# Attention prologue: key residuals split group by group, with the tensor engine's start-up waits and the bias and weight loads rearranged

A Trainium2 kernel in raw Bass, reviewed for correctness before it was run.

## The reference

~~~python
import math
import jax, jax.numpy as jnp
from jax import lax
import numpy as np
D_MODEL = 1024
BATCH = 1
SEQ = 512
DEPTH = 1
DEC_BATCH = 1
DEC_SEQ = 2048
PAST_LEN = 128
MIX_WIDTH = D_MODEL
FOURIER_WIDTH = D_MODEL // 2
N_FOURIER_GROUPS = 4
FOURIER_GROUP = FOURIER_WIDTH // N_FOURIER_GROUPS
HEAD_DIM = 64
N_HEADS = (MIX_WIDTH - FOURIER_WIDTH) // HEAD_DIM
N_KV_HEADS = 2
Q_PER_KV = N_HEADS // N_KV_HEADS
ATTN_WIDTH = N_HEADS * HEAD_DIM
KV_WIDTH = N_KV_HEADS * HEAD_DIM
IN_WIDTH = FOURIER_WIDTH + ATTN_WIDTH + 2 * KV_WIDTH
WINDOW = 128
BLOCK = 128
D_FF = 4 * D_MODEL
LN_EPS = 1e-5
DEEPNORM_ALPHA = (2.0 * DEPTH) ** 0.25
DEEPNORM_BETA = (8.0 * DEPTH) ** -0.25
NEG_BIG = -1e30
kernel_name = 'hymba_fnet_swa_alibi_deepnorm_encoder'
def layer_norm(x, g, b):
    xf = x.astype(jnp.float32)
    mu = jnp.mean(xf, axis=-1, keepdims=True)
    var = jnp.mean(jnp.square(xf - mu), axis=-1, keepdims=True)
    y = (xf - mu) * lax.rsqrt(var + LN_EPS) * g.astype(jnp.float32) + b.astype(jnp.float32)
    return y.astype(x.dtype)
def alibi_slopes():
    h = jnp.arange(N_HEADS, dtype=jnp.float32)
    return jnp.exp2(-8.0 * (h + 1.0) / N_HEADS)
def fourier_mix(u, w_fourier):
    B, S, _ = u.shape
    ug = u.reshape(B, S, N_FOURIER_GROUPS, FOURIER_GROUP).astype(jnp.float32)
    f = jnp.real(jnp.fft.fft2(ug, axes=(1, 3), norm='ortho')).astype(u.dtype)
    out = jnp.einsum('bsgc,gcd->bsgd', f, w_fourier)
    return out.reshape(B, S, FOURIER_WIDTH)
def windowed_attention(q, k, v, sink_logits):
    B, S, _ = q.shape
    nb = S // BLOCK
    qb = q.reshape(B, nb, BLOCK, N_KV_HEADS, Q_PER_KV, HEAD_DIM)
    def band(t):
        t = t.reshape(B, S, N_KV_HEADS, HEAD_DIM)
        tp = jnp.pad(t, ((0, 0), (WINDOW, WINDOW), (0, 0), (0, 0)))
        tp = tp.reshape(B, nb + 2, BLOCK, N_KV_HEADS, HEAD_DIM)
        return jnp.concatenate([tp[:, :-2], tp[:, 1:-1], tp[:, 2:]], axis=2)
    kb = band(k)
    vb = band(v)
    scale = 1.0 / math.sqrt(HEAD_DIM)
    scores = jnp.einsum('bnqkgd,bnskd->bnkgqs', qb, kb,
                        preferred_element_type=jnp.float32) * scale
    qi = jnp.arange(BLOCK)
    si = jnp.arange(3 * BLOCK)
    rel = si[None, :] - WINDOW - qi[:, None]
    dist = jnp.abs(rel).astype(jnp.float32)
    key_pos = jnp.arange(nb)[:, None] * BLOCK + si[None, :] - WINDOW
    valid = (jnp.abs(rel) <= WINDOW)[None, :, :] & ((key_pos >= 0) & (key_pos < S))[:, None, :]
    slopes = alibi_slopes().reshape(N_KV_HEADS, Q_PER_KV)
    scores = scores - slopes[:, :, None, None] * dist
    scores = jnp.where(valid[None, :, None, None], scores, NEG_BIG)
    sink = sink_logits.astype(jnp.float32).reshape(N_KV_HEADS, Q_PER_KV)[None, None, :, :, None, None]
    m = jnp.maximum(jnp.max(scores, axis=-1, keepdims=True), sink)
    p = jnp.exp(scores - m)
    denom = jnp.sum(p, axis=-1, keepdims=True) + jnp.exp(sink - m)
    probs = (p / denom).astype(v.dtype)
    out = jnp.einsum('bnkgqs,bnskd->bnqkgd', probs, vb)
    return out.reshape(B, S, ATTN_WIDTH)
def encoder_layer(x, w_in, w_fourier, sink_logits, w_out, ln_mix_g, ln_mix_b,
                  w_ff1, w_ff2, ln_ffn_g, ln_ffn_b):
    proj = x @ w_in
    c1 = FOURIER_WIDTH
    c2 = c1 + ATTN_WIDTH
    c3 = c2 + KV_WIDTH
    u = proj[..., :c1]
    q = proj[..., c1:c2]
    k = proj[..., c2:c3]
    v = proj[..., c3:]
    heads = jnp.concatenate([fourier_mix(u, w_fourier),
                             windowed_attention(q, k, v, sink_logits)], axis=-1)
    x = layer_norm(DEEPNORM_ALPHA * x + heads @ w_out, ln_mix_g, ln_mix_b)
    h = jnp.square(jax.nn.relu(x @ w_ff1))
    x = layer_norm(DEEPNORM_ALPHA * x + h @ w_ff2, ln_ffn_g, ln_ffn_b)
    return x
def trunk(x, ln_emb_g, ln_emb_b, w_in, w_fourier, sink_logits, w_out, ln_mix_g, ln_mix_b,
          w_ff1, w_ff2, ln_ffn_g, ln_ffn_b):
    x = layer_norm(x, ln_emb_g, ln_emb_b)
    for l in range(DEPTH):
        x = encoder_layer(x, w_in[l], w_fourier[l], sink_logits[l], w_out[l],
                          ln_mix_g[l], ln_mix_b[l], w_ff1[l], w_ff2[l],
                          ln_ffn_g[l], ln_ffn_b[l])
    return x
def setup_inputs(seed: int = 0) -> dict:
    key = jax.random.key(seed)
    ks = jax.random.split(key, 16)
    f32 = jnp.float32
    nrm = lambda k, shape, s: jax.random.normal(k, shape, f32) * s
    return {
        'x_prompt': nrm(ks[0], (BATCH, SEQ, D_MODEL), 1.0),
        'x_sample': nrm(ks[1], (DEC_BATCH, DEC_SEQ, D_MODEL), 1.0),
        'ln_emb_g': 1.0 + nrm(ks[2], (D_MODEL,), 0.02),
        'ln_emb_b': nrm(ks[3], (D_MODEL,), 0.02),
        'w_in': nrm(ks[4], (DEPTH, D_MODEL, IN_WIDTH), D_MODEL ** -0.5),
        'w_fourier': nrm(ks[5], (DEPTH, N_FOURIER_GROUPS, FOURIER_GROUP, FOURIER_GROUP), FOURIER_GROUP ** -0.5),
        'sink_logits': nrm(ks[6], (DEPTH, N_HEADS), 0.5),
        'w_out': nrm(ks[7], (DEPTH, MIX_WIDTH, D_MODEL), DEEPNORM_BETA * MIX_WIDTH ** -0.5),
        'ln_mix_g': 1.0 + nrm(ks[8], (DEPTH, D_MODEL), 0.02),
        'ln_mix_b': nrm(ks[9], (DEPTH, D_MODEL), 0.02),
        'w_ff1': nrm(ks[10], (DEPTH, D_MODEL, D_FF), D_MODEL ** -0.5),
        'w_ff2': nrm(ks[11], (DEPTH, D_FF, D_MODEL), DEEPNORM_BETA * D_FF ** -0.5),
        'ln_ffn_g': 1.0 + nrm(ks[12], (DEPTH, D_MODEL), 0.02),
        'ln_ffn_b': nrm(ks[13], (DEPTH, D_MODEL), 0.02),
    }
def reference(x_prompt, x_sample, ln_emb_g, ln_emb_b, w_in, w_fourier, sink_logits, w_out,
              ln_mix_g, ln_mix_b, w_ff1, w_ff2, ln_ffn_g, ln_ffn_b):
    y_prompt = trunk(x_prompt, ln_emb_g, ln_emb_b, w_in, w_fourier, sink_logits, w_out,
                     ln_mix_g, ln_mix_b, w_ff1, w_ff2, ln_ffn_g, ln_ffn_b)
    y_sample = trunk(x_sample, ln_emb_g, ln_emb_b, w_in, w_fourier, sink_logits, w_out,
                     ln_mix_g, ln_mix_b, w_ff1, w_ff2, ln_ffn_g, ln_ffn_b)
    return (y_prompt, y_sample)
_drawn_inputs = setup_inputs
def setup_inputs(seed=0):
    import zlib
    import numpy as np
    out = dict(_drawn_inputs(seed))
    spreads = {}
    factors = {'ln_emb_b': 2.796,
     'sink_logits': 8.0,
     'ln_mix_g': 7.653,
     'ln_mix_b': 7.287,
     'ln_ffn_g': 8.284,
     'ln_ffn_b': 7.924}
    for name, (base, spread) in spreads.items():
        noise = np.random.default_rng([zlib.crc32(name.encode()), seed]).standard_normal(out[name].shape)
        drawn = base * np.exp(spread * noise) if base else spread * noise
        out[name] = __import__('jax').numpy.asarray(drawn.astype(out[name].dtype))
    for name, factor in factors.items():
        out[name] = (out[name] * factor).astype(out[name].dtype)
    return out
~~~

## The kernel before

This version passed the check below.

Parts that the change does not touch are left out, as marked.

~~~python
import itertools
import math
from contextlib import ExitStack
import numpy as np
import concourse.bass as bass
from concourse import mybir
F32 = mybir.dt.float32
F32R = mybir.dt.float32r
ACT = mybir.ActivationFunctionType
ALU = mybir.AluOpType
P = 128
D = 1024
KT = D // P
SEQS = ((0, 512), (512, 2048))
TOK = sum(s for _, s in SEQS)
GRP = 512
NG = TOK // GRP
TPG = GRP // P
NT = TOK // P
FOUR = 512
NFG = 4
FOURIER_HALF = P // 2
HD = 64
NH = 8
NKV = 2
QPK = NH // NKV
IN_W = FOUR + NH * HD + 2 * NKV * HD
KROW = NH * HD
VROW = KROW + NKV * HD
FROW = VROW + NKV * HD
UNITS = IN_W // P
FF = 4 * D
EPS = 1e-5
ALPHA = 2.0 ** 0.25
QSCALE = -1.0 / math.sqrt(HD)
BIG = 1e30
UP_GROUPS = ((0, 512), (1024, 384), (1792, 384))
UP_ORDER = (("P1", "A11", "B11"), ("P6", "S2", "T2"), ("P2", "A12", "B21"), ("P5", "S1", "T1"), ("P7", "S3", "T3"),
            ("P4", "A22", "T4"), ("P3", "S4", "B22"))
DOWN_ORDER = (("P1", "A11", "B11"), ("P6", "S2", "T2"), ("P2", "A12", "B21"), ("P7", "S3", "T3"), ("P5", "S1", "T1"),
              ("P4", "A22", "T4"), ("P3", "S4", "B22"))
H_ORDER = ("A11", "A12", "A22", "S1", "S2", "S3", "S4")
T_ORDER = ("T1", "T3", "T4", "T2")
X_SLOT = {b: j for j, (_, _, b) in enumerate(UP_ORDER)}
# ... lines 45 to 56 left out
class Phase:
# ... lines 58 to 64 left out
    def sb(self, name, shape, dt=F32):
        return self.ctx.enter_context(self.nc.sbuf_tensor(f"{self.phase}_{name}", shape, dt))
    def ps(self, name, shape):
        return self.ctx.enter_context(self.nc.psum_tensor(f"{self.phase}_{name}", shape, F32))
    def sem(self, name):
        self.used.append(self.nc.alloc_semaphore(f"{self.phase}_{name}"))
# ... lines 71 to 73 left out
def embed_project(nc, held, x, ln_g, ln_b, w_in, ident, ident_d, xn_d, proj_d, w2_d, t_d, w1_d, ws_d, k_raw, place, load_mixing,
                  load_short_unit, load_sine_unit, load_table, stage_st, short_parts):
    FC = 3 * P
    REST = IN_W - FC
    with ExitStack() as ctx:
# ... lines 79 to 86 left out
        xg = [xg_own, shared[:, TPG * D:(TPG + 1) * D]]
        xt_hi = al.sb("xt_hi", [P, KT, GRP], F32R)
        xt_lo = al.sb("xt_lo", [P, KT, GRP], F32R)
        stage = al.sb("stage", [P, 4, GRP])
        stats = al.sb("stats", [P, TPG, 2, 6])
        mv = al.sb("mv", [P, TPG, 2])
# ... lines 93 to 100 left out
        WR = len(w_rest)
# ... lines 102 to 116 left out
        PLAIN = FROW - FC
# ... lines 118 to 126 left out
        def _(sp):
# ... lines 128 to 153 left out
            def load_up(p):
                sp.wait_ge(t_st[p], 2 * (NG - 1) * 16 + 16)
                sp.dma_start(quad[:, p, :, :], w1_d[p * P:(p + 1) * P, :].rearrange("p (b c) -> p b c", b=4)
                             ).then_inc(quad_ld[p], 16)
            def store_up(p):
                sp.wait_ge(quad_done, 4 * (NG - 1) + p + 1)
                to = ws_d[p * P:(p + 1) * P, :].rearrange("p (l h c) -> p l h c", l=2, h=2)
                for h in range(2):
                    sp.dma_start(to[:, :, 1 - h, :], quad[:, p, 2 * h:2 * h + 2, :]).then_inc(t_st[p], 16)
            def body(g, more, first=False):
                for j in range(TPG):
                    sp.wait_ge(xn_ready, g * TPG + j + 1)
                    sp.dma_start(xn_d[bass.ds(g * GRP + j * P, P), :], x_nrm[:, j, :]).then_inc(xn_st[j], 16)
                if more:
                    load_quad(g, 0)
# ... lines 169 to 178 left out
                for i in (1, 0, *range(2, UNITS)):
                    m = rows[i]
                    if i:
                        sp.wait_ge(stage_done, g * UNITS + UNITS + i + 1)
                        sp.sem_inc(passed, 1)
                    sp.dma_start(proj_d[m * P:(m + 1) * P, bass.ds(g * GRP, GRP)], stage[:, i % 4, :]
                                 ).then_inc(stage_st[i % 4], 16)
                    if not more and i == 3:
# ... lines 187 to 192 left out
                    if not more and i == 5:
                        sp.wait_ge(stage_st[0], 16 * (uses(0) * (NG - 1) + 2))
                        sp.wait_ge(short_folded, 1)
                        load_sine_unit(sp)
# ... lines 197 to 204 left out
            body(0, True, True)
            with sp.Fori(1, NG - 1) as g:
                body(g, True)
            body(NG - 1, False)
            for s in range(2):
                sp.wait_ge(t_st[s], 16 * (2 * (NG - 1) + 3))
            for j in range(TPG):
                sp.wait_ge(xn_st[j], 16 * (NG + 1))
        @block.gpsimd
        def _(pool):
            def load_x(g):
                for j in range(TPG):
                    pool.wait_ge(x_free, (g - 1) * TPG + j + 1)
                    pool.dma_start(x_in[:, j, :], x[bass.ds(g * GRP + j * P, P), :]).then_inc(x_ld[j], 16)
            def inverse_std_of(j):
                pool.wait_ge(stats_done, j + 1)
# ... lines 221 to 232 left out
            for j in range(TPG):
                inverse_std_of(j)
            with pool.Fori(1, NG) as g:
                load_x(g)
                inverse_std(g)
        @block.vector
        def _(dve):
# ... lines 240 to 299 left out
            def up_sums(p):
                b = quad[:, p, :, :]
                dve.wait_ge(quad_ld[p], 16 * (2 * (NG - 1) + 1))
                dve.tensor_tensor(b[:, 2, :], b[:, 3, :], b[:, 2, :], ALU.add)
                dve.drain()
# ... lines 305 to 325 left out
            dve.drain()
            with dve.Fori(1, NG) as g:
                moments(g)
                dve.wait_ge(rstd_done, g + TPG)
# ... lines 330 to 336 left out
            for p in range(2):
                up_sums(p)
            dve.wait_ge(turned, KT * (NG + 1))
            for j in range(TPG):
                dve.wait_ge(xn_st[j], 16 * (NG + 1))
            for i, (raw, hi, lo) in enumerate(first_tables):
                if i == 2:
                    for p in range(2):
                        dve.wait_ge(t_st[p], 16 * (2 * (NG - 1) + 3))
                dve.wait_ge(t_raw_ld[i], 16)
                dve.tensor_copy(hi, raw)
# ... lines 348 to 355 left out
        def _(act):
# ... lines 357 to 391 left out
            body(0, True)
            with act.Fori(1, NG) as g:
                body(g, False)
        @block.tensor
        def _(pe):
# ... lines 397 to 430 left out
            body(0, True)
            with pe.Fori(1, NG) as g:
                body(g, False)
def half_sums(u, n, op):
# ... lines 435 to 468 left out
def fourier(nc, held, proj_d, mixing, ident, u_short, sine_folds, short_table, tables, raw_tables, t_ld, folding, heads_d, stage_st,
            out_st, load_keys_values, load_queries):
    SHORT, LONG = (size for _, size in SEQS)
    ODD, HALF = 512, LONG // 8
    COUNT, WIDE, STEP = even_columns(LONG)
    EVEN = COUNT * STEP
# ... lines 475 to 477 left out
    COS_AT = (0, EVEN + ODD)
    SIN_AT = (EVEN + 2 * ODD, EVEN)
# ... lines 480 to 482 left out
    N = len(units)
    LEFT_ROW = (HD, 0, HD + 32, 32)
    BY_ACT, BY_DVE = range(0, 5), (0, 5, 6)
    ENDS = {0: 0, 3: 2, 4: 3, 5: 4, 6: 5}
    with ExitStack() as ctx:
# ... lines 488 to 507 left out
        U_LD = {"sine0": 32, "sine1": 32, "left_short": 64, "left": 64, "cosine0": 16, "cosine1": 16}
# ... lines 509 to 514 left out
        def stores(slot):
            return 16 * (len(range(slot, UNITS, 4)) * NG + 1)
        def folds(n):
            if n == 1:
# ... lines 519 to 825 left out
                    pe.matmul(bank[:, b + 2, 0:ODD], mix[:, g, i % 2, :], y_long[:, g, EVEN:], start=True, stop=True
                              ).then_inc(mixed_long, 1)
            turn(0)
            for n in range(N):
                sums(n, 0)
                if n + 1 < N:
                    turn(n + 1)
                if n == 1:
                    make_mix()
                sums(n, 1)
                if n == 5:
                    mix_short()
            mix_long()
def attend(nc, held, bias_d, ident, operands, load_queries, heads_d, fourier_st, ot_st, load_w_out, load_first_heads):
    AHEAD = {"scores": 6, "bias": 5, "exp": 4, "turn": 3, "high": 2, "rest": 1, "values": 0}
    NB = NT
    PT_BANK = (0, 1, 2, 0, 1, 2, 0, 1)
    PT_BACK = (2, 2, 5, 3, 3, 3, 3, 3)
    with ExitStack() as ctx:
        al = Phase(nc, ctx, "c", held)
        k_raw, vt_raw, q_raw, snk, k_ld, v_ld, q_ld, snk_in = operands
        bias = al.sb("bias", [P, NH, 3 * P])
        ka = al.sb("ka", [P, NKV, TOK], F32R)
        kb = al.sb("kb", [P, NKV, TOK], F32R)
        v_rows = al.sb("v_rows", [P, NB, NKV, HD])
        qs = al.sb("qs", [P, 2, NH, P], F32R)
        prob = al.sb("prob", [P, 4, 3 * P])
        neg_sink = al.sb("neg_sink", [P, 2, NH])[:, 0, :]
        nmax = al.sb("nmax", [P, 2, NH])
        esink = al.sb("esink", [P, 2, NH])
        esum = al.sb("esum", [P, 2, NH])
        den = al.sb("den", [P, 2, NH])
        rden = al.sb("rden", [P, 2, NH])
        p_t = al.sb("p_t", [P, 4, 3 * P])
        o_nrm = al.sb("o_nrm", [P, 2, NH, HD])
        ot = al.sb("ot", [P, 2, 4, P])
        sc = al.ps("sc", [P, 2, 512])
        pt = al.ps("pt", [P, 3, 512])
        tr = al.ps("tr", [P, 4, P])
        pv = al.ps("pv", [P, 2, NH, HD])
        bias_in = al.sem("bias_in")
        k_rounded, k_split = al.sem("k_rounded"), al.sem("k_split")
        v_turned = al.sem("v_turned")
        v_done = al.sem("v_done")
        q_rounded, q_split = al.sem("q_rounded"), al.sem("q_split")
        sc_done, biased, exp_done = al.sem("sc_done"), al.sem("biased"), al.sem("exp_done")
        pt_done, p_t_done = al.sem("pt_done"), al.sem("p_t_done")
        pv_done, sink_arg, sink_exp = al.sem("pv_done"), al.sem("sink_arg"), al.sem("sink_exp")
        o_nrm_done = al.sem("o_nrm_done")
        tr_done, ot_done = al.sem("tr_done"), al.sem("ot_done")
        block = al.block()
        FIRST, MID, LAST = (1, 2), (0, 1, 2), (0, 1)
        firsts = [t // P for t, _ in SEQS]
        lasts = [(t + s) // P - 1 for t, s in SEQS]
        def window(b):
            return FIRST if b in firsts else LAST if b in lasts else MID
        def blocks(eng, body):
            b = 0
            while b < NB:
                run = 0
                while b and b + run + 1 < NB and window(b + run) == MID and window(b + run + 1) == MID:
                    run += 1
                if run >= 4:
                    pairs = run // 2
                    with eng.Fori(0, pairs) as i:
                        for j in range(2):
                            body(i * 2 + (b + j), (b + j) % 2, MID, MID)
                    b += 2 * pairs
                else:
                    body(b, b % 2, window(b), window(b + 1) if b + 1 < NB else None)
                    b += 1
        def wait(eng, sem, count):
            if not isinstance(count, int) or count > 0:
                eng.wait_ge(sem, count)
        def at(stage, b, s, h, kbs, nxt):
            h += AHEAD[stage]
            if h >= NH:
                return (b + 1, 1 - s, h - NH, nxt) if nxt else None
            return (b, s, h, kbs) if h >= 0 else None
        def steps(eng, step, before):
            for h in range(-AHEAD["scores"], 0):
                step(0, 0, h, window(0), window(1))
            def body(b, s, kbs, nxt):
                for h in range(NH):
                    before(b, s, h, nxt)
                    step(b, s, h, kbs, nxt)
            blocks(eng, body)
        def v_bank(i):
            return pt[:, i, :] if i < 3 else sc[:, i - 3, :]
        def turned_v(i):
            return v_bank(i).rearrange("p (b v d) -> p b v d", v=NKV, d=HD)
        passed, passed_pool, passed_dve = al.sem("passed"), al.sem("passed_pool"), al.sem("passed_dve")
        heads_v = heads_d[FOUR:, :].rearrange("(k p) t -> p k t", p=P)
        @block.sync
        def _(sp):
            sp.dma_start(bias[:], bias_d).then_inc(bias_in, 16)
            load_w_out(sp)
            def store(b, s, kbs, nxt):
                sp.wait_ge(ot_done, b + 1)
                sp.sem_inc(passed, 1)
                sp.dma_start(heads_v[:, :, bass.ds(b * P, P)], ot[:, s, :, :]).then_inc(ot_st[s], 16)
            blocks(sp, store)
        @block.gpsimd
        def _(pool):
            def load_q(b, s):
                wait(pool, q_split, b - 1)
                load_queries(pool, b, s)
            def round_q(b, s):
                wait(pool, sc_done, (b - 1) * NH)
                pool.sem_inc(passed_pool, 1)
                pool.wait_ge(q_ld[s], (b - s) * 16 + 32)
                pool.sem_inc(passed_pool, 1)
                pool.tensor_copy(qs[:, s, :, :], q_raw[:, s, :, :]).then_inc(q_rounded, 1)
            round_q(0, 0)
            round_q(1, 1)
            def body(b, s, kbs, nxt):
                if not isinstance(b, int) or b + 2 < NB:
                    load_q(b + 2, s)
                if not isinstance(b, int) or b + 2 < NB:
                    round_q(b + 2, s)
            blocks(pool, body)
            pool.wait_ge(fourier_st, 16)
            pool.wait_ge(ot_st[0], 16 * 3)
            load_first_heads(pool)
        @block.vector
        def _(dve):
            dve.wait_ge(snk_in, 16)
            dve.tensor_scalar(neg_sink[:], snk[:], -1.0, None, ALU.mult)
            for g in range(NG):
                tok = slice(g * GRP, (g + 1) * GRP)
                dve.wait_ge(k_rounded, g + 1)
                dve.tensor_tensor(kb[:, :, tok], k_raw[:, :, tok], ka[:, :, tok].bitcast(F32), ALU.subtract
                                  ).then_inc(k_split, 1)
            def rest_q(b, s):
                dve.wait_ge(q_rounded, b + 1)
                dve.tensor_tensor(qs[HD:P, s, :, :], q_raw[HD:P, s, :, :], qs[HD:P, s, :, :].bitcast(F32),
                                  ALU.subtract).then_inc(q_split, 1)
            def add_bias(b, s, h, kbs):
                w = len(kbs) * P
                wait(dve, pt_done, b * NH + h - 3)
                dve.wait_ge(sc_done, b * NH + h + 1)
                dve.sem_inc(passed_dve, 1)
                dve.tensor_tensor_reduce(prob[:, h % 4, 0:w], sc[:, h % 2, 0:w],
                                         bias[:, h, kbs[0] * P:kbs[0] * P + w], 1.0, neg_sink[:, h:h + 1],
                                         ALU.add, ALU.min, nmax[:, s, h:h + 1]).then_inc(biased, 1)
            def denominators(b, s):
                dve.wait_ge(sink_exp, b + 1)
                dve.tensor_tensor(den[:, s, :], esum[:, s, :], esink[:, s, :], ALU.add)
                dve.drain()
                dve.reciprocal(rden[:, s, :], den[:, s, :])
                dve.drain()
            def normalise(b, s):
                wait(dve, tr_done, b - 1)
                if isinstance(b, int) and b == 0:
                    dve.wait_ge(fourier_st, 16)
                dve.wait_ge(pv_done, b * NH + NH)
                dve.tensor_tensor(o_nrm[:, s, :, :], pv[:, s, :, :],
                                  rden[:, s, :].unsqueeze(2).to_broadcast([P, NH, HD]), ALU.mult
                                  ).then_inc(o_nrm_done, 1)
            def sink_minus_max(b, s):
                dve.drain()
                dve.tensor_tensor(esink[:, s, :], nmax[:, s, :], neg_sink[:], ALU.subtract
                                  ).then_inc(sink_arg, 1)
            def step(b, s, h, kbs, nxt):
                if (now := at("bias", b, s, h, kbs, nxt)):
                    add_bias(*now)
            def before(b, s, h, nxt):
                later = not (isinstance(b, int) and b == 0)
                if h == 0 and nxt:
                    rest_q(b + 1, 1 - s)
                if h == 1 and later:
                    normalise(b - 1, 1 - s)
                if h == 3:
                    sink_minus_max(b, s)
                if h == 5:
                    denominators(b, s)
            dve.drain()
            dve.wait_ge(bias_in, 16)
            rest_q(0, 0)
            steps(dve, step, before)
            normalise(NB - 1, (NB - 1) % 2)
        @block.scalar
        def _(act):
            for g in range(NG):
                tok = slice(g * GRP, (g + 1) * GRP)
                act.wait_ge(k_ld[g], 32)
                act.copy(ka[:, :, tok], k_raw[:, :, tok]).then_inc(k_rounded, 1)
            for i in range(NG):
                act.wait_ge(v_turned, i + 1)
                act.copy(v_rows[:, i * TPG:(i + 1) * TPG, :, :], turned_v(i)).then_inc(v_done, 1)
            def exponentials(b, s, h, kbs):
                w = len(kbs) * P
                act.wait_ge(biased, b * NH + h + 1)
                act.activation(prob[:, h % 4, 0:w], prob[:, h % 4, 0:w], ACT.Exp, bias=nmax[:, s, h:h + 1],
                               scale=-1.0, accum_out=esum[:, s, h:h + 1]).then_inc(exp_done, 1)
            def high_p(b, s, h, kbs):
                w = len(kbs) * P
                wait(act, pv_done, b * NH + h - 3)
                act.wait_ge(pt_done, b * NH + h + 1)
                act.copy(p_t[:, h % 4, 0:w], pt[:, PT_BANK[h], 0:w]).then_inc(p_t_done, 1)
            def sinks(b, s):
                act.wait_ge(sink_arg, b + 1)
                act.activation(esink[:, s, :], esink[:, s, :], ACT.Exp).then_inc(sink_exp, 1)
            def outputs(b, s):
                act.wait_ge(tr_done, b + 1)
                wait(act, ot_st[s], (b - s) * 8)
                act.copy(ot[:, s, :, :], tr[:]).then_inc(ot_done, 1)
            def step(b, s, h, kbs, nxt):
                for stage, work in (("exp", exponentials), ("high", high_p)):
                    if (now := at(stage, b, s, h, kbs, nxt)):
                        work(*now)
            def before(b, s, h, nxt):
                later = not (isinstance(b, int) and b == 0)
                if h == 4:
                    sinks(b, s)
                if h == 6 and later:
                    outputs(b - 1, 1 - s)
            steps(act, step, before)
            outputs(NB - 1, (NB - 1) % 2)
        @block.tensor
        def _(pe):
            def scores(b, s, h, kbs):
                w = len(kbs) * P
                wait(pe, biased, b * NH + h - 1)
                if h == 0:
                    pe.wait_ge(q_split, b + 1)
                out, keys = sc[:, h % 2, 0:w], bass.ds((b + (kbs[0] - 1)) * P, w)
                pe.matmul(out, qs[:, s, h, :], kb[:, h // QPK, keys], start=True, stop=False)
                pe.matmul(out, qs[:, s, h, :], ka[:, h // QPK, keys], start=False, stop=True
                          ).then_inc(sc_done, 1)
            def turn(b, s, h, kbs):
                wait(pe, p_t_done, b * NH + (h - PT_BACK[h] + 1))
                pe.wait_ge(exp_done, b * NH + h + 1)
                for i in range(len(kbs)):
                    mm = pe.transpose(pt[:, PT_BANK[h], i * P:(i + 1) * P], prob[:, h % 4, i * P:(i + 1) * P],
                                      ident[:])
                mm.then_inc(pt_done, 1)
            def values(b, s, h, kbs):
                if h == 0:
                    wait(pe, o_nrm_done, b - 1)
                pe.wait_ge(p_t_done, b * NH + h + 1)
                for i, kb_ in enumerate(kbs):
                    mm = pe.matmul(pv[:, s, h, :], p_t[:, h % 4, i * P:(i + 1) * P],
                                   v_rows[:, bass.ds(b + (kb_ - 1), 1), h // QPK, :], start=i == 0,
                                   stop=i == len(kbs) - 1)
                mm.then_inc(pv_done, 1)
            def outputs(b, s):
                wait(pe, ot_done, b)
                pe.wait_ge(o_nrm_done, b + 1)
                flat = o_nrm[:, s, :, :].rearrange("p h d -> p (h d)")
                for i in range(4):
                    mm = pe.transpose(tr[:, i, :], flat[:, i * P:(i + 1) * P], ident[:])
                mm.then_inc(tr_done, 1)
            pe.wait_ge(v_ld, 16)
            for i in range(NG):
                for j in range(TPG):
                    tok = slice((i * TPG + j) * P, (i * TPG + j + 1) * P)
                    mm = pe.transpose(v_bank(i)[:, j * P:(j + 1) * P], vt_raw[:, tok], ident[:])
                mm.then_inc(v_turned, 1)
            keep_busy(pe, tr[:].rearrange("p i t -> p (i t)"), ident[:], vt_raw[:, 0:512], 3)
            pe.wait_ge(k_split, NG)
            pe.wait_ge(v_done, NG)
            def step(b, s, h, kbs, nxt):
                for stage, work in (("scores", scores), ("turn", turn), ("values", values)):
                    if (now := at(stage, b, s, h, kbs, nxt)):
                        work(*now)
            def before(b, s, h, nxt):
                if h == 5 and not (isinstance(b, int) and b == 0):
                    outputs(b - 1, 1 - s)
            steps(pe, step, before)
            outputs(NB - 1, (NB - 1) % 2)
def fourier_channels(g):
    c = list(range(FOURIER_HALF))
    if g >= 2:
        c[0], c[32] = c[32], c[0]
    return c
def fourier_columns():
    cos = [g * P + c for g in range(NFG) for c in fourier_channels(g)]
    sin = [g * P + (P - c if c else P // 2) for g in range(NFG) for c in fourier_channels(g)]
    return cos + sin
def even_columns(n):
    wide = min(n // 4 + 2, 258)
    return (1, wide, 144) if n == 512 else (2, wide, 272)
def shape_constants():
    out = {"ident": np.eye(P, dtype=np.float32)}
    turn = 2 * np.pi * (np.outer(np.arange(P), np.arange(P)) % P) / P
    cos, sin = np.cos(turn), np.sin(turn)
    chan = np.zeros((P, NFG, 2, P))
    for g in range(NFG):
        c = np.array(fourier_channels(g))
        ends = c == 0
        from_cos = np.where(ends, (cos[:, [0]] + cos[:, [P // 2]]) / 2, cos[:, c])
        for mirrored in range(2):
            from_sin = np.where(ends, (cos[:, [0]] - cos[:, [P // 2]]) / 2, sin[:, c] * (1 if mirrored else -1))
            chan[:, g, mirrored, :] = np.concatenate([from_sin, from_cos] if g % 2 else [from_cos, from_sin], 1)
    out["chan"] = chan / math.sqrt(P)
    for i, (_, n) in enumerate(SEQS):
        q, (count, wide, step) = n // 4, even_columns(n)
        s = np.arange(1, q + 1)[:, None]
        even, odd = np.zeros(count * step, int), 2 * np.arange(q) + 1
        for chunk in range(count):
            even[chunk * step:chunk * step + wide] = 2 * (chunk * wide + np.arange(wide))
        used = np.arange(count * step) % step < wide
        half_row = np.where(s == q, 0.5, 1.0) / math.sqrt(n)
        def arg(t):
            return 2 * np.pi * (s * t[None, :] % n) / n
        out[f"table{i}"] = np.concatenate([np.cos(arg(even)) * (used & (even <= n // 2)), np.sin(arg(odd)),
                                           np.cos(arg(odd)), np.sin(arg(even)) * (used & (even < n // 2))], 1) * half_row
    rel = np.arange(3 * P)[None, :] - P - np.arange(P)[:, None]
    slope = 2.0 ** (-8.0 * (np.arange(NH) + 1) / NH)
    dist = np.abs(rel)
    out["bias"] = np.where(dist[:, None, :] <= P, slope[None, :, None] * dist[:, None, :], BIG)
    return {k: v.astype(np.float32) for k, v in out.items()}
def mix_rows(n):
    g, q, half = pair_of(n // 2)[0], pair_of(n // 2)[1], n % 2
    tok0 = UP_GROUPS[g][0] + half * UP_GROUPS[g][1] + q * P
    return slice(tok0, tok0 + P)
def mix_out(nc, held, xn_d, heads_d, ln_g, ln_b, ident, place, place2, w_ld, x1_d, xb_d, first_tiles, ot_st, mixed_st,
            load_x_first, load_w_first):
    with ExitStack() as ctx:
        al = Phase(nc, ctx, "d", held)
        gain, shift, b12 = place2[:, 0:D], place2[:, D:2 * D], place2[:, 2 * D:2 * D + 4 * P]
        yg = place2[:, 2 * D + 4 * P:4 * D + 4 * P].rearrange("p (s c) -> p s c", s=2)
        w_hi = al.sb("w_hi", [P, KT, D], F32R)
        w_lo = al.sb("w_lo", [P, KT, D], F32R)
        h_raw, xn, h_ld, xn_ld = first_tiles
        h_hi = al.sb("h_hi", [P, 2, KT, P], F32R)
        h_lo = al.sb("h_lo", [P, 2, KT, P], F32R)
        y = al.sb("y", [P, 2, D])
        x1 = al.sb("x1", [P, 2, D])
        mixed = place[:, KT * D - 2 * 7 * 4 * P:].rearrange("p (s j c) -> p s j c", s=2, j=7)
        eps = al.sb("eps", [P, 1])
        mhalf = al.sb("mhalf", [P, 1])
        stats = al.sb("stats", [P, 2, 2, 6])
        mv = al.sb("mv", [P, 2, 2])
        var_eps = al.sb("var_eps", [P, 2])
        rstd = al.sb("rstd", [P, 2])
        mix = al.ps("mix", [P, 2, 2, 512])
        turn = al.ps("turn", [P, 2, 2, 512])
        const_in, const_set = al.sem("const_in"), al.sem("const_set")
        w_hi_done, w_split = al.sem("w_hi_done"), al.sem("w_split")
        h_hi_done, h_split = al.sem("h_hi_done"), al.sem("h_split")
        mix_done, y_done = al.sem("mix_done"), al.sem("y_done")
        stats_done, var_done, rstd_done = al.sem("stats_done"), al.sem("var_done"), al.sem("rstd_done")
        x1_done, x1_st = al.sem("x1_done"), al.sems("x1_st", 2)
        turned, quarters_done, mixed_done = al.sem("turned"), al.sem("quarters_done"), al.sem("mixed_done")
        heads_v = heads_d.rearrange("(k p) t -> p k t", p=P)
        w_raw = [place[:, k * D:(k + 1) * D] for k in range(KT)]
        block = al.block()
        @block.sync
        def _(sp):
            sp.dma_start(gain, ln_g.partition_broadcast(P)).then_inc(const_in, 16)
            sp.dma_start(shift, ln_b.partition_broadcast(P)).then_inc(const_in, 16)
            for n in range(NT):
                sp.wait_ge(x1_done, n + 1)
                sp.dma_start(x1_d[mix_rows(n), :], x1[:, n % 2, :]).then_inc(x1_st[n % 2], 16)
                if n % 2 and n > 2:
                    q = n // 2 - 1
# ... lines 1184 to 1347 left out
def mlp_up(nc, held, xb_d, w1_d, ws_d, h_d, first, xb_st, h_st, h_sum_st, load_down):
    NP = FF // (2 * P)
    NPROD = len(UP_ORDER)
    W_SLOT = {"A11": (0, 0), "A12": (0, 1), "S1": (0, 2), "S2": (0, 3), "A22": (1, 0), "S3": (1, 1), "S4": (1, 2)}
    BANK = {"P1": 0, "P2": 0, "P6": 1, "P7": 1, "P5": 2, "P3": 2, "P4": 3}
    with ExitStack() as ctx:
# ... lines 1354 to 1356 left out
        NFIRST = len(x_first_ld)
# ... lines 1358 to 1381 left out
        LAST = len(UP_GROUPS) - 1
# ... lines 1383 to 1395 left out
        def _(sp):
# ... lines 1397 to 1419 left out
            def body(g, p, s, start, end):
# ... lines 1421 to 1429 left out
                if not end:
                    if not (g == LAST and isinstance(p, int) and p == NP - 2):
                        load_w(n + 2, s, 0 if isinstance(p, int) and p == NP - 2 else p + 2)
                    else:
                        sp.wait_ge(h_st[11], 16 * (NP + 1))
# ... lines 1435 to 1461 left out
        def _(dve):
# ... lines 1463 to 1503 left out
            def body(g, p, s, start, end):
# ... lines 1505 to 1520 left out
                if g == 0 and not start and not end:
                    w_sums(n + 1, 1 - s, isinstance(p, int) and p == 1)
                if more and not (start and g == 0):
                    wa_low_raw(n + 1, 1 - s)
# ... lines 1525 to 1557 left out
        def _(act):
# ... lines 1559 to 1564 left out
            def wa_high_sum(g, n, s):
                if g:
                    act.wait_ge(w_sum_ld, (n - NP) * 16 + 48)
                elif isinstance(n, int) and n < 2:
                    act.wait_ge(w_sum_ld, n * 16 + 16)
                else:
# ... lines 1571 to 1691 left out
def mlp_down(nc, held, x1_d, h_d, w2_d, t_d, ln_g, ln_b, out_d, raw_first, op_ld, last_pair):
    NK = FF // (2 * P)
    NPROD = len(DOWN_ORDER)
    NQ = max(half for _, half in UP_GROUPS) // P
    R = 8
    LAST = len(UP_GROUPS) - 1
    steps = [(g, j, k) for g in range(len(UP_GROUPS)) for j in range(NPROD) for k in range(NK)]
    SET = {"P1": 0, "P6": 1, "P2": 0, "P7": 1, "P5": 0, "P4": 1, "P3": 0}
# ... lines 1700 to 1702 left out
    with ExitStack() as ctx:
# ... lines 1704 to 1900 left out
        def _(pe):
            FREED = {"P1": ("P4", -1), "P6": ("P3", -1), "P2": ("P1", 0), "P7": ("P6", 0), "P5": ("P2", 0),
                     "P4": ("P7", 0), "P3": ("P5", 0)}
            AGAIN = ("P2", "P7", "P3")
# ... lines 1905 to 1917 left out
            TAIL = len(steps) - 6
# ... lines 1919 to 1929 left out
def build(nc, d, s, y):
    held = []
    with ExitStack() as ctx:
        ident = ctx.enter_context(nc.sbuf_tensor("ac_ident", [P, P], F32))
        snk = ctx.enter_context(nc.sbuf_tensor("c_snk", [P, NH], F32))
        ctx.enter_context(nc.sbuf_tensor("pad", [P, 24], F32))
        vt_raw = ctx.enter_context(nc.sbuf_tensor("c_vt_raw", [P, TOK], F32))
        wf = vt_raw[:, 0:NFG * P].rearrange("p (g d) -> p g d", d=P)
        chan = vt_raw[:, NFG * P:3 * NFG * P].rearrange("p (g i r) -> p g i r", i=2, r=P)
        q_raw = ctx.enter_context(nc.sbuf_tensor("c_q_raw", [P, 2, NH, P], F32))
        k_raw = ctx.enter_context(nc.sbuf_tensor("c_k_raw", [P, NKV, TOK], F32))
        u_short = q_raw[:].rearrange("p s h t -> p (s h t)").rearrange("p (i t) -> p i t", t=SEQS[0][1])
        u_short_ld = nc.alloc_semaphore("b_u_short_ld")
# ... lines 1943 to 1946 left out
        t_raw_ld = [nc.alloc_semaphore(f"b_t_raw_ld{i}") for i in range(5)]
        in_ld, snk_in, v_ld = (nc.alloc_semaphore(name) for name in ("b_in_ld", "c_snk_in", "c_v_ld"))
        k_ld = [nc.alloc_semaphore(f"c_k_ld{g}") for g in range(NG)]
# ... lines 1950 to 1961 left out
        u_sine_ld = nc.alloc_semaphore("b_u_sine_ld")
        stage_st = [nc.alloc_semaphore(f"a_stage_st{slot}") for slot in range(4)]
# ... lines 1964 to 1976 left out
        with ExitStack() as over:
            for i, width in enumerate((wide[0], wide[1], wide[1])):
                if i == 2:
                    at = 2 * (wide[0] + wide[1])
                    rest = over.enter_context(nc.sbuf_tensor("b_folding", [P, (TPG + 3) * D - at], F32))
                tile = over.enter_context(nc.sbuf_tensor(f"b_table{i}", [P, 2, width], F32R))
# ... lines 1983 to 1986 left out
        place_ab = parts.enter_context(nc.sbuf_tensor("ab_place", [P, (TPG + 3) * D + 4 * IN_W], F32))
# ... lines 1988 to 1992 left out
        with ExitStack() as stages:
            q_ld = [nc.alloc_semaphore(f"c_q_ld{slot}") for slot in range(2)]
            out_st = [nc.alloc_semaphore(f"b_out_st{i}") for i in range(5)]
            q_view = s["proj"][0:KROW, :].rearrange("(h d) t -> d h t", d=HD)
            def load_keys_values(sp):
                for g in range(NG):
                    tok = slice(g * GRP, (g + 1) * GRP)
                    for half in range(2):
                        sp.dma_start(k_raw[half * HD:(half + 1) * HD, :, tok],
# ... lines 2002 to 2012 left out
            x_more = stages.enter_context(nc.sbuf_tensor("u_x_first", [P, 3, 4 * 512], F32))
# ... lines 2014 to 2020 left out
            x_ld = [nc.alloc_semaphore(f"u_x_first_ld{j}") for j in range(3)]
            w_ld = [nc.alloc_semaphore(f"u_w_ld{slot}") for slot in range(2)]
            w_out_ld = [nc.alloc_semaphore(f"d_w_ld{k}") for k in range(KT)]
            ot_st = [nc.alloc_semaphore(f"c_ot_st{slot}") for slot in range(2)]
            mixed_st = [nc.alloc_semaphore(f"d_mixed_st{slot}") for slot in range(2)]
# ... lines 2026 to 2033 left out
            with ExitStack() as mixing:
                place = mixing.enter_context(nc.sbuf_tensor("d_place", [P, KT * D], F32))
                h_raw = mixing.enter_context(nc.sbuf_tensor("d_h_raw", [P, 2, KT, P], F32))
                xn = mixing.enter_context(nc.sbuf_tensor("d_xn", [P, 2, D], F32))
                h_ld = [nc.alloc_semaphore(f"d_h_ld{slot}") for slot in range(2)]
                xn_ld = [nc.alloc_semaphore(f"d_xn_ld{slot}") for slot in range(2)]
# ... lines 2040 to 2052 left out
            h_st = {c: nc.alloc_semaphore(f"u_h{c}_st") for c in (11, 21, 22)}
            h_sum_st = nc.alloc_semaphore("u_h_sum_st")
            op_ld = [nc.alloc_semaphore(f"e_op_ld{slot}") for slot in range(8)]
# ... lines 2056 to 2063 left out
def kernel(x_prompt, x_sample, ln_emb_g, ln_emb_b, w_in, w_fourier, sink_logits, w_out, ln_mix_g, ln_mix_b,
# ... lines 2065 to 2080 left out
    d = {k: nc.dram_tensor(k, v.shape, F32, kind="ExternalInput").ap() for k, v in host.items()}
# ... lines 2082 to 2084 left out
    s = {k: nc.dram_tensor(f"s_{k}", shape, F32, kind="Internal").ap() for k, shape in scratch.items()}
    y = nc.dram_tensor("y", (TOK, D), F32, kind="ExternalOutput").ap()
# ... lines 2087 to 2090 left out
~~~

## The change

The change shortens the start of the attention phase. The vector engine forms the first key group's residual and the first query residual early, then two more groups, and spreads the last two over blocks 1 and 2. The tensor engine starts scoring once the first key group is split; it waits for the remaining groups at block 4 and for the turned values at the first value product. The sync queue lets the bias table land before it starts the output weights.

~~~diff
--- before.py
+++ after.py
@@ -918,8 +918,9 @@
         heads_v = heads_d[FOUR:, :].rearrange("(k p) t -> p k t", p=P)
         @block.sync
         def _(sp):
             sp.dma_start(bias[:], bias_d).then_inc(bias_in, 16)
+            sp.wait_ge(bias_in, 16)
             load_w_out(sp)
             def store(b, s, kbs, nxt):
                 sp.wait_ge(ot_done, b + 1)
                 sp.sem_inc(passed, 1)
@@ -950,9 +951,9 @@
         @block.vector
         def _(dve):
             dve.wait_ge(snk_in, 16)
             dve.tensor_scalar(neg_sink[:], snk[:], -1.0, None, ALU.mult)
-            for g in range(NG):
+            def rest_k(g):
                 tok = slice(g * GRP, (g + 1) * GRP)
                 dve.wait_ge(k_rounded, g + 1)
                 dve.tensor_tensor(kb[:, :, tok], k_raw[:, :, tok], ka[:, :, tok].bitcast(F32), ALU.subtract
                                   ).then_inc(k_split, 1)
@@ -994,15 +995,20 @@
                 if h == 0 and nxt:
                     rest_q(b + 1, 1 - s)
                 if h == 1 and later:
                     normalise(b - 1, 1 - s)
+                if isinstance(b, int) and 1 <= b <= NG - 3 and h == 6:
+                    rest_k(b + 2)
                 if h == 3:
                     sink_minus_max(b, s)
                 if h == 5:
                     denominators(b, s)
+            rest_k(0)
+            rest_q(0, 0)
+            rest_k(1)
+            rest_k(2)
             dve.drain()
             dve.wait_ge(bias_in, 16)
-            rest_q(0, 0)
             steps(dve, step, before)
             normalise(NB - 1, (NB - 1) % 2)
         @block.scalar
         def _(act):
@@ -1048,8 +1054,10 @@
                 w = len(kbs) * P
                 wait(pe, biased, b * NH + h - 1)
                 if h == 0:
                     pe.wait_ge(q_split, b + 1)
+                    if isinstance(b, int) and b == GRP // P:
+                        pe.wait_ge(k_split, NG)
                 out, keys = sc[:, h % 2, 0:w], bass.ds((b + (kbs[0] - 1)) * P, w)
                 pe.matmul(out, qs[:, s, h, :], kb[:, h // QPK, keys], start=True, stop=False)
                 pe.matmul(out, qs[:, s, h, :], ka[:, h // QPK, keys], start=False, stop=True
                           ).then_inc(sc_done, 1)
@@ -1062,8 +1070,10 @@
                 mm.then_inc(pt_done, 1)
             def values(b, s, h, kbs):
                 if h == 0:
                     wait(pe, o_nrm_done, b - 1)
+                    if isinstance(b, int) and b == 0:
+                        pe.wait_ge(v_done, NG)
                 pe.wait_ge(p_t_done, b * NH + h + 1)
                 for i, kb_ in enumerate(kbs):
                     mm = pe.matmul(pv[:, s, h, :], p_t[:, h % 4, i * P:(i + 1) * P],
                                    v_rows[:, bass.ds(b + (kb_ - 1), 1), h // QPK, :], start=i == 0,
@@ -1082,10 +1092,9 @@
                     tok = slice((i * TPG + j) * P, (i * TPG + j + 1) * P)
                     mm = pe.transpose(v_bank(i)[:, j * P:(j + 1) * P], vt_raw[:, tok], ident[:])
                 mm.then_inc(v_turned, 1)
             keep_busy(pe, tr[:].rearrange("p i t -> p (i t)"), ident[:], vt_raw[:, 0:512], 3)
-            pe.wait_ge(k_split, NG)
-            pe.wait_ge(v_done, NG)
+            pe.wait_ge(k_split, 1)
             def step(b, s, h, kbs, nxt):
                 for stage, work in (("scores", scores), ("turn", turn), ("values", values)):
                     if (now := at(stage, b, s, h, kbs, nxt)):
                         work(*now)
~~~

## The check

The check is the build for the chip, then a run in the instruction-level simulator with its race detector on. The run must end, and the outputs must be finite and agree with the reference within bounds. The ways it can end:

A. it passes
B. a data race: two accesses to the same memory (SBUF, PSUM or DRAM) that nothing orders, a PSUM bank conflict among them
C. a semaphore race: a wait that different increments can meet, or an increment or clear that is not ordered with a wait and can change what the wait sees
D. deadlock or hang: instructions wait on each other for ever, whether the build finds the cycle, the simulator stops, or the run times out
E. NaN or inf turns up in an output or on the way
F. wrong values: finite, but they differ from the reference by more than the check allows
G. a read of memory that was never written or still holds another tile's data, or an access out of bounds
H. the build refuses the kernel: no space, an operand or instruction that the hardware rules do not allow, or a check of the builder such as low-precision accumulation
I. the chip stops the program with an error

## The review, before the run

The constants are NG = 5, NB = 20 and TPG = 4. Blocks 0–3 are the short sequence.

**PSUM banks shared by turned values and scores (least trusted).** `v_bank` returns `pt[:, i, :] if i < 3 else sc[:, i - 3, :]`. Value groups 3 and 4 are therefore transposed into `sc[:, 0, :]` and `sc[:, 1, :]`. ACT reads them with `act.copy(v_rows[...], turned_v(i)).then_inc(v_done, 1)`.

The first `scores` calls write the same two banks through `out = sc[:, h % 2, 0:w]`. The old `pe.wait_ge(v_done, NG)` ahead of `steps` ordered those writes after ACT's reads. It now sits in `values(0, ...)`, which is the last stage (AHEAD 0), six steps after the first score.

What remains before `scores(0, 0, 0)`:
- `wait(pe, biased, -1)` emits nothing.
- `pe.wait_ge(k_split, 1)` needs only `rest_k(0)`, which needs `k_rounded` ≥ 1. That is ACT's first key copy.
- `pe.wait_ge(q_split, 1)` needs Pool's `round_q(0, 0)` and DVE's `rest_q(0, 0)`.

ACT issues all five key copies before its first value copy. None of these waits therefore implies that any value copy is done. `scores(0, 0, 1)` has `biased` count 0, so it also goes straight into `sc[:, 1]`.

Scores h = 2 and 3 wait only for `biased` 1 and 2. `add_bias` for h ≤ 3 has no `pt_done` wait, so DVE can also read these banks while ACT reads them. PE first meets ACT's later work at `turn(0, 0, 0)`, through `exp_done` ≥ 1. By then four score tiles may have been written.

PE's score writes and ACT's value reads thus touch the same bytes with nothing between them. The Trainium skill's PSUM page also makes two engines on one bank and quadrant a collision. If it went unreported, columns 0–255 of each bank, which hold value blocks 12, 13, 16 and 17, could reach `v_rows` as scores.

**The `pt` banks.** `turn(0, 0, 0)` waits for `exp_done` ≥ 1. ACT's exponentials follow all its value copies in program order, so value groups 0–2 are safe.

**Key groups.** Blocks 0–3 read keys only from blocks 0–3, which is group 0 and is covered by `k_split` ≥ 1. `ka` is covered through `k_rounded`, then DVE, then `k_split`. Block 4 has window FIRST and reads group 1. It is an integer trip in `blocks` and waits for `k_split` ≥ 5 at h = 0. Later blocks follow it.

**Increment count on `k_split`.** Three come from the prologue, `rest_k(3)` at block 1 h = 6, and `rest_k(4)` at block 2 h = 6. The total is five, all from DVE in order, and both trips are integers outside the `Fori`.

**Deadlock.** `scores(4, 0)` is issued by PE at block 3, h = 2. DVE reaches `rest_k(4)` after `add_bias(3, 2)`. That needs `sc_done` 27 and `pt_done` 23, both issued by PE earlier. ACT's key copies depend only on loads. No cycle was found.

**`rest_q(0, 0)` moved earlier.** It waits for `q_rounded` 1. Pool's first rounding needs only the query load, so DVE cannot stick there.

**`neg_sink`.** The `dve.drain()` still precedes `steps`.

**`k_raw` read later.** It is a separate allocation in the outer stack. No visible load writes it during attention.

**Value rows.** `values(0, ...)` waits for `v_done` 5 before the first read of `v_rows`.

**Bias wait on sync.** One DMA adds 16 and both waits ask for 16. It only delays the weight load.

**Shapes, dtypes and numerics.** The operations and operands are unchanged; only their order moves.

Chances: A 4%, B 86%, C 1%, D 2%, E 1%, F 4%, G 1%, H 0.5%, I 0.5%.

Forecast: B.

## The result

The version failed with a data race.

~~~text
PsumBankConflict: PSUM bank conflict (core 0): PE WRITE(c_sc) and the earlier Activation READ(c_sc) both use PSUM bank 0, partitions 0-31, and nothing orders them: the earlier instruction is Activation instruction #189 and engine PE is only synchronized with Activation instructions through #181. Two engines may not access one 2048-byte PSUM bank within the same 32-partition quadrant at the same time, reads included and whether or not their bytes overlap (here partitions 0-127 on Activation and 0-127 on PE): the bank is one single-ported RAM per partition and the hardware does not arbitrate. On trn2 the NEFF runs to completion and NRT reports TRAINIUM_NC_ERROR_TYPE_PSUM_COLLISION (NRT_EXEC_COMPLETED_WITH_ERR, code 1004), a colliding read can return corrupted data and a colliding Activation or DVE write is mostly dropped; measured for every pairing of a PE write, an Activation read or write and a DVE read or write in one block, clean across quadrants and across banks. Order the two with a semaphore wait, or put them on different banks. (neuron-cc's scheduler fences such pairs, in a pass concourse does not run; Tile serializes the accesses to each PSUM bank.)
Prior Instruction I-3170 : ACT TensorCopy wait:S[c_v_turned]>=4 out=[dt.float32@c_v_rows_set+1536:[[2560, 128], [1, 512]]] in=[dt.float32@c_sc_set:[[1024, 128], [1, 512]]]  update:S[c_v_done]++1
Current Instruction I-3722 :  PE Matmult wait:S[c_q_split]>=1 out=[dt.float32@c_sc_set:[[1024, 128], [1, 256]]] in=[dt.float32r@c_kb_set:[[5120, 128], [1, 256]], dt.float32r@c_qs_set:[[2048, 128], [1, 128]]] start_tensor_calc=True stop_tensor_calc=False tile_size=(128, 128) tile_position=(0, 0) 
~~~

## The repair

A later version passed the same check. Against the failing version:

~~~diff
--- before.py
+++ after.py
@@ -1006,25 +1006,29 @@
             rest_q(0, 0)
             rest_k(1)
             rest_k(2)
             dve.drain()
             dve.wait_ge(bias_in, 16)
             steps(dve, step, before)
             normalise(NB - 1, (NB - 1) % 2)
         @block.scalar
         def _(act):
-            for g in range(NG):
+            def high_k(g):
                 tok = slice(g * GRP, (g + 1) * GRP)
                 act.wait_ge(k_ld[g], 32)
                 act.copy(ka[:, :, tok], k_raw[:, :, tok]).then_inc(k_rounded, 1)
+            for g in range(3):
+                high_k(g)
             for i in range(NG):
                 act.wait_ge(v_turned, i + 1)
                 act.copy(v_rows[:, i * TPG:(i + 1) * TPG, :, :], turned_v(i)).then_inc(v_done, 1)
+            for g in range(3, NG):
+                high_k(g)
             def exponentials(b, s, h, kbs):
                 w = len(kbs) * P
                 act.wait_ge(biased, b * NH + h + 1)
                 act.activation(prob[:, h % 4, 0:w], prob[:, h % 4, 0:w], ACT.Exp, bias=nmax[:, s, h:h + 1],
                                scale=-1.0, accum_out=esum[:, s, h:h + 1]).then_inc(exp_done, 1)
             def high_p(b, s, h, kbs):
                 w = len(kbs) * P
                 wait(act, pv_done, b * NH + h - 3)
                 act.wait_ge(pt_done, b * NH + h + 1)
@@ -1065,20 +1069,18 @@
                 wait(pe, p_t_done, b * NH + (h - PT_BACK[h] + 1))
                 pe.wait_ge(exp_done, b * NH + h + 1)
                 for i in range(len(kbs)):
                     mm = pe.transpose(pt[:, PT_BANK[h], i * P:(i + 1) * P], prob[:, h % 4, i * P:(i + 1) * P],
                                       ident[:])
                 mm.then_inc(pt_done, 1)
             def values(b, s, h, kbs):
                 if h == 0:
                     wait(pe, o_nrm_done, b - 1)
-                    if isinstance(b, int) and b == 0:
-                        pe.wait_ge(v_done, NG)
                 pe.wait_ge(p_t_done, b * NH + h + 1)
                 for i, kb_ in enumerate(kbs):
                     mm = pe.matmul(pv[:, s, h, :], p_t[:, h % 4, i * P:(i + 1) * P],
                                    v_rows[:, bass.ds(b + (kb_ - 1), 1), h // QPK, :], start=i == 0,
                                    stop=i == len(kbs) - 1)
                 mm.then_inc(pv_done, 1)
             def outputs(b, s):
                 wait(pe, ot_done, b)
                 pe.wait_ge(o_nrm_done, b + 1)
@@ -1088,18 +1090,19 @@
                 mm.then_inc(tr_done, 1)
             pe.wait_ge(v_ld, 16)
             for i in range(NG):
                 for j in range(TPG):
                     tok = slice((i * TPG + j) * P, (i * TPG + j + 1) * P)
                     mm = pe.transpose(v_bank(i)[:, j * P:(j + 1) * P], vt_raw[:, tok], ident[:])
                 mm.then_inc(v_turned, 1)
             keep_busy(pe, tr[:].rearrange("p i t -> p (i t)"), ident[:], vt_raw[:, 0:512], 3)
             pe.wait_ge(k_split, 1)
+            pe.wait_ge(v_done, NG)
             def step(b, s, h, kbs, nxt):
                 for stage, work in (("scores", scores), ("turn", turn), ("values", values)):
                     if (now := at(stage, b, s, h, kbs, nxt)):
                         work(*now)
             def before(b, s, h, nxt):
                 if h == 5 and not (isinstance(b, int) and b == 0):
                     outputs(b - 1, 1 - s)
             steps(pe, step, before)
             outputs(NB - 1, (NB - 1) % 2)
~~~

## Which parts matter

Each of these was run through the same check:

- only the part of the repair at lines 1015 to 1015 (from `for g in range(NG):`) of the failing version: deadlocked ("DeadlockException: Deadlock detected! / simulate(): machine quiescent with 21 timeline(s) still parked — deadlock: /   core 0 I-2448: parked on SemWait { wait: SyncWait { sync_type: semaphore, id: 157, ant_name: Some("c_ot_done"), wait_mode: sem_ge_imm, wait_value: Some(1), wait_reg: None }, receive_overhead_ns: 0 }")
- only the part of the repair at lines 1074 to 1075 (from `if isinstance(b, int) and b == 0:`) of the failing version: failed with a data race, as before
- only the part of the repair at lines 1097 to 1097 (from `def step(b, s, h, kbs, nxt):`) of the failing version: passed the check

## Why

**The fault.** `v_bank` lends the two score banks to the turned values: `return pt[:, i, :] if i < 3 else sc[:, i - 3, :]`. Value groups 3 and 4 sit in `sc[:, 0, :]` and `sc[:, 1, :]` until ACT copies them to `v_rows`. Scores write the same banks through `out = sc[:, h % 2, 0:w]`.

The earlier version held PE at `pe.wait_ge(v_done, NG)` before `steps`. The change removed that wait and put it inside `values`, where it comes before the first read of `v_rows` but after the first score writes. The same semaphore had also been the only thing ordering ACT's reads of `sc` before PE's first score writes.

**How the message comes about.** The prior instruction waits for `c_v_turned` ≥ 4 and writes `c_v_rows` at offset 1536. With 4 × 2 × 64 = 512 elements per group, 1536 is group i = 3, read from `sc[:, 0, :]`.

The current instruction is a PE matmul that waits for `c_q_split` ≥ 1, reads 256 columns of `kb` and has start True and stop False. That is the first matmul of `scores` for block 0, h = 0, whose window FIRST is two blocks wide.

PE's knowledge of ACT comes from `pe.wait_ge(k_split, 1)` and `q_split` ≥ 1. DVE raises `k_split` with `rest_k(0)` and `q_split` right after it, and `rest_k(0)` waited only for `k_rounded` ≥ 1, the first key copy. ACT's code order is key copies 0–4, then value copies 0–4, so value copy 3 is eight copies after key copy 0. At one instruction per copy that fits the tool's #181 and #189.

**What removes it.** The inserted `pe.wait_ge(v_done, NG)` before `steps` passed the check on its own. It is a cure and not a silencer. Each `v_done` increment rides on the ACT copy that reads the bank, so five of them mean that groups 3 and 4 have been read. The later DVE reads of `sc` follow through `sc_done`.

**What has nothing to do with it.**
- Deleting `pe.wait_ge(v_done, NG)` from `values` alone still raced. By the code that wait is redundant even in the failing version: `turn(0, 0, 0)` already waits for an exponential that ACT issues after all its value copies.
- Splitting ACT's key copies around the value copies is not needed for the check. It puts value copies ahead of key groups 3 and 4, so the restored wait depends on less ACT work. Any time gained is not shown.
- The staged `rest_k`, `k_split` ≥ NG at block 4, the early `rest_q(0, 0)` and the sync wait on `bias_in` all stayed in the passing run with the inserted wait alone.

**The deadlocked part.** Its printed range is the single line `for g in range(NG):`. If only that became `def high_k(g):`, nothing calls it and `k_rounded` never rises. DVE then stops in its prologue at `dve.wait_ge(k_rounded, g + 1)` for g = 0. PE stops at `pe.wait_ge(k_split, 1)` before `steps`. ACT's `outputs`, which alone raise `ot_done`, are never reached, so the sync engine's `store` for block 0 stays parked on `c_ot_done` ≥ 1. This is a missing producer, not a cycle. The exact text of that run is inferred from the line range.

**Not settled.** The report names only bank 0. By the code, score h = 1 against value group 4 in `sc[:, 1, :]` is just as unordered, and so is DVE's early `add_bias` read against ACT's. Whether values would have come out wrong is not shown. A narrower wait (`v_done` ≥ 4 before score h = 0 and ≥ 5 before h = 1) would also fit the bank map; not run.

## On a chip

Yes, whenever the two accesses overlap in time or the score lands before the copy. The Trainium skill's PSUM page says a PE write meeting a ScalarE read in one bank and quadrant raises `PSUM_COLLISION` (status 1004) and can give the reader wrong data, and a score landing before the copy would replace the turned values in the 256 columns it writes. Whether either happens on a given run depends on engine timing, which nothing here shows.

## The review in hindsight

The review was right, in cause and in letter. The deciding step was to read `v_bank` and see that value groups 3 and 4 live in `sc`. It then listed what still stood before `scores(0, 0, 0)`: "`pe.wait_ge(k_split, 1)` needs only `rest_k(0)`, which needs `k_rounded` ≥ 1. That is ACT's first key copy." Together with "ACT issues all five key copies before its first value copy", this gives the gap that the tool reports between #181 and #189.

It also closed the neighbouring suspicions correctly. The `pt` banks are ordered through `exp_done`, `k_split` reaches five, and block 4 is an integer trip. The passing run with only the wait restored bears out that `k_split` reaches five, since those changes remained in it; that block 4 is an integer trip rests on the code. In that run the restored wait also orders the `pt` banks, so the point about `exp_done` rests on the code.

## What to carry to other kernels

When a wait is moved later or narrowed, list everything it ordered, not only the data its name suggests. Here `v_done` guarded the reads of `v_rows` and also the release of two borrowed PSUM banks. Where a bank has a second use during start-up, find the first write of the next use and trace which instruction of the earlier reader its remaining waits reach. A wait on an engine's first copy says nothing about the copies it issues later.
